# A change to a kernel

A Trainium2 kernel in raw Bass. Each change is traced through the code before it is run; then its result is given, and at the end why.

## The inputs

From the reference program:

~~~python
D_MODEL = 1024
BATCH = 1
SEQ = 256
DEPTH = 2
DEC_BATCH = 8
DEC_SEQ = 4
PAST_LEN = 1024
PAGE_SIZE = 128
HEAD_DIM = 64
N_HEADS_A = D_MODEL // (2 * HEAD_DIM)
N_HEADS_B = D_MODEL // (2 * HEAD_DIM)
W_A = N_HEADS_A * HEAD_DIM
W_B = N_HEADS_B * HEAD_DIM
MIX_WIDTH = W_A + W_B
SPLITS = (W_A, 2 * W_A, 3 * W_A, 3 * W_A + W_B, 3 * W_A + 2 * W_B)
DILATED_BRANCHES = ((128, 1), (512, 4), (2048, 16))
MAX_WINDOW = 2048
Q_BLOCK = 128
D_FF = 2816
N_EXPERTS = 8
TOP_K = 2
D_FF_EXPERT = 3584
N_DENSE = (DEPTH + 1) // 2
N_MOE = DEPTH // 2
DEEPNORM_ALPHA = (2 * DEPTH) ** 0.25
DEEPNORM_BETA = (8 * DEPTH) ** -0.25
SB_BIAS_INIT = -7.0
LN_EPS = 1e-5
RMS_EPS = 1e-6
kernel_name = 'hybrid_dilated_stickbreaking_decode_step'
~~~

The reference program's inputs, by name, type and shape:

~~~text
x_prompt: float32 [1, 256, 1024]
x_sample: float32 [8, 4, 1024]
cache_sb_k: float32 [2, 80, 128, 8, 64]
cache_sb_v: float32 [2, 80, 128, 8, 64]
cache_swa_k: float32 [2, 8, 1024, 8, 64]
cache_swa_v: float32 [2, 8, 1024, 8, 64]
page_table: int32 [8, 8]
w_in: float32 [2, 1024, 3072]
sb_bias: float32 [2, 8]
g_mix_a: float32 [2, 512]
g_mix_b: float32 [2, 512]
w_o: float32 [2, 1024, 1024]
ln_mix_g: float32 [2, 1024]
ln_mix_b: float32 [2, 1024]
ln_ffn_g: float32 [2, 1024]
ln_ffn_b: float32 [2, 1024]
w_gate: float32 [1, 1024, 2816]
w_up: float32 [1, 1024, 2816]
w_down: float32 [1, 2816, 1024]
w_router: float32 [1, 1024, 8]
we_gate: float32 [1, 8, 1024, 3584]
we_up: float32 [1, 8, 1024, 3584]
we_down: float32 [1, 8, 3584, 1024]
~~~

## The kernel

This version passes the check below. Parts that the changes do not touch are left out, as marked.

~~~python
from contextlib import ExitStack
import numpy as np
import concourse.bass as bass
from concourse import mybir
F32 = mybir.dt.float32
I32 = mybir.dt.int32
ALU = mybir.AluOpType
ACT = mybir.ActivationFunctionType
AX = mybir.AxisListType.X
P = 128
D = 1024
KD = D // P
SEQ, NS, DEC = 256, 8, 4
LAYERS = 2
HEADS, HD = 8, 64
HP = HEADS // 2
WID = HEADS * HD
PAST, PAGE = 1024, 128
PAGES = PAST // PAGE
SAMPLE = NS * DEC
ROWS = (P, P, SAMPLE)
T = len(ROWS)
TOK = SEQ + SAMPLE
FF, FFE, EXPERTS = 2816, 3584, 8
CH = 512
FPC = CH // P
SLOT = KD * CH
NSLOT = 7
TOP_K = 2
ITEM = 128
PASSES = -(-TOK // ITEM)
ITEMS = TOP_K * TOK // ITEM + EXPERTS
SPARSE = 512
SWA_TILES = 5
SWA_KEYS = SWA_TILES * P
KTILES = PAGES + SWA_TILES
GSEQ = P // SAMPLE
GROUPS = NS // GSEQ
SCALE = HD ** -0.5
ALPHA = (2 * LAYERS) ** 0.25
LN_EPS, RMS_EPS = 1e-5, 1e-6
BIG = 1e34
NEG = -1e30
BRANCHES = ((128, 1), (512, 4), (2048, 16))
def position_tables():
    def ln_count(dist):
        n = sum((dist % d == 0) & (dist <= w) for w, d in BRANCHES)
        return np.where((dist >= 0) & (n > 0), np.log(np.maximum(n, 1)), NEG)
# ... lines 49 to 62 left out
    def by_group(a):
        a = a.transpose(2, 0, 1, 3, 4).reshape(GROUPS, P, SAMPLE)
        return a.transpose(1, 0, 2)
    tok = np.arange(P)[:, None, None] + P * np.arange(T)[None, :, None]
    one = np.ones((1, 1, EXPERTS))
    tabs = {
        "distance": dist, "ln_branches": ln_count(dist), "strict_mask": np.where(dist > 0, 0.0, NEG),
        "past_bias": np.tile(past.reshape(HEADS * DEC, SWA_KEYS), (P // (HEADS * DEC), 1)),
# ... lines 71 to 73 left out
        == np.arange(SAMPLE)[None, None, :],
# ... lines 75 to 82 left out
class Steps:
    def __init__(self, eng, sem):
        self.eng, self.sem, self.n, self.base = eng, sem, 0, None
    def value(self):
        return self.n if self.base is None else self.base + self.n
    def go(self, ins):
        self.n += 1
        ins.then_inc(self.sem, 1)
    def did(self, ins):
        self.go(ins)
        self.eng.wait_ge(self.sem, self.value())
PROJ_SLOTS = ((2, 3, 4, 5, 6, 0), (6, 1, 0, 2, 3, 4))
WO_SLOTS = ((1, 0), (1, 0))
CYCLE = ((2, 3, 4, 5, 6, 1, 0), (2, 3, 4, 5, 6, 1, 0))
DENSE_CHUNKS = [(c, min(FPC, FF // P - FPC * c)) for c in range(-(-FF // CH))]
DENSE_F = FF // P
DOWN_WHOLE = len(DENSE_CHUNKS) - 2
MOE_CHUNKS = FFE // CH
MOE_F = FFE // P
UNITS_Q, UNITS_KV = FPC, T
PROJ_UNITS = 2 * UNITS_Q + 4 * UNITS_KV
def attention_order():
    heads = {s: [2 * s, 2 * s + 1] for s in range(GSEQ)}
    heads.update({5: [8, 9, 10], 6: [11, 12, 13], 7: [14, 15]})
    steps = []
    woven = {(5, 4): [("turn", 0), ("value", 0)], (6, 0): [("value", 1)], (6, 8): [("value", 2)],
             (7, 6): [("value", 3)], (7, 9): [("select", 0)]}
    for s in range(NS):
        mine = heads.get(s, [])
        gap = {2: 6, 3: 4}.get(len(mine))
        for j in range(KTILES):
            if mine and j % gap == 0 and 0 < j // gap <= len(mine):
                steps.append(("probs", mine[j // gap - 1]))
            steps += woven.get((s, j), [])
            steps.append(("key", s, j))
            if mine and j % gap == 0 and j // gap < len(mine):
                steps.append(("score", mine[j // gap]))
        if s % GSEQ == GSEQ - 1:
            steps.append(("weigh", s // GSEQ))
    steps += [("turn", 1)] + [("value", s) for s in range(4, NS)] + [("select", 1)]
    return steps
ORDER = attention_order()
HEAD_ORDER = [(1, h) for h in range(HEADS)] + [(0, h) for h in range(HEADS)]
UNITS_OF = {"key": 1, "probs": 1, "turn": 4}
UNIT_AT, ATT_UNITS = {}, 0
for _step in ORDER:
    UNIT_AT[_step] = ATT_UNITS
    ATT_UNITS += UNITS_OF.get(_step[0], 0)
VALUES_AT = [0] * GSEQ + [1, 0] * (GSEQ // 2)
LAST_THERE = [max((x for x in range(s) if VALUES_AT[x] == VALUES_AT[s]), default=None) for s in range(NS)]
HALF = PAGES // 2
OUT_UNITS = 2 * (NS + GROUPS)
def out_unit(L, s):
    return OUT_UNITS * L + 2 * (s + s // GSEQ)
ITEM_LOADS = 3 * MOE_CHUNKS
def hybrid_decode_step(nc, ins, outs):
    y_p, y_s, sbk_p, sbv_p, sbk_s, sbv_s, swk_p, swv_p, swk_s, swv_s = outs
    ctx = ExitStack()
    with ctx:
        def sb(name, shape, dt=F32):
            return ctx.enter_context(nc.sbuf_tensor(name, shape, dt))
        def sem(name):
            return ctx.enter_context(nc.semaphore(name))
        ring = sb("ring", [P, NSLOT * SLOT])
        xT = sb("xT", [P, KD * TOK])
# ... lines 148 to 156 left out
        sb_probT = sb("sb_probT", [P, PAGES + 1, P])
        swa_probT = sb("swa_probT", [P, SWA_TILES + 1, P])
        own_head = sb("own_head", [P, HEADS])
        token_of = sb("token_of", [P, GROUPS, SAMPLE])
# ... lines 161 to 165 left out
        dstat = sb("dstat", [P, 4])
        pages = sb("pages", [1, NS * PAGES], I32)
        plan = sb("plan", [1, ITEMS + 2], I32)
        psum = ctx.enter_context(nc.psum_tensor("psum", [P, 8 * CH], F32))
        def bank(b, n=1):
            return psum[:, b * CH:(b + n) * CH]
        xTv = xT[:, :].rearrange("p (k t) -> p k t", k=KD)
        kv = kv_or_h[:, 0:T * 4 * WID].rearrange("p (t g f) -> p t g f", t=T, g=4)
# ... lines 174 to 178 left out
        probs = xT[:, 0:PAST + SAMPLE]
        keeps = xT[:, PAST + SAMPLE:2 * (PAST + SAMPLE) + 1]
        own_o = keeps[:, 0:2 * WID].rearrange("p (m d) -> p m d", m=2)
        att, att_at = ring[:, 2 * SLOT:7 * SLOT], [0]
        def take_att(*shape):
            n = int(np.prod(shape))
            v = att[:, att_at[0]:att_at[0] + n]
            att_at[0] += n
            assert att_at[0] <= 5 * SLOT
            return v.rearrange("p (a b) -> p a b", b=shape[-1]) if len(shape) > 1 else v
        k_half = [take_att(PAGES // 2, WID) for _ in range(3)]
        k_swa = take_att(SWA_TILES, WID)
        v_sb = [take_att(PAGES, WID), att[:, 0:PAGES * WID].rearrange("p (a b) -> p a b", b=WID)]
        v_swa = [take_att(SWA_TILES, WID), k_swa]
        kstage = take_att(4, WID)
        swa_s = take_att(SWA_KEYS + SAMPLE)
# ... lines 195 to 207 left out
        NI = ITEMS + 1
        def rows_of(where, at, n, m):
            return where[:, at:at + n * m].rearrange("p (t e) -> p t e", t=n)
# ... lines 211 to 223 left out
        tp_full, tp_free = sem("transposes_done"), sem("transposes_copied")
# ... lines 225 to 229 left out
        vsb_in, vswa_in = ([sem(f"{name}{a}") for a in range(2)] for name in ("vsb_in", "vswa_in"))
        qblk_ready = sem("qblk_ready")
        d_scored, sb_exped, swa_taken = sem("dec_scored"), sem("sb_exponentials"), sem("swa_scores_taken")
        sb_new_masked, swa_exped = sem("sb_new_masked"), sem("swa_exponentials")
        sb_weights, swa_weights = sem("sb_weights"), sem("swa_weights")
        d_o, d_ocopied = sem("dec_o_done"), sem("dec_o_copied")
# ... lines 236 to 248 left out
        act_step, dve_step, dve_tail = sem("act_step"), sem("dve_step"), sem("dve_tail")
        KHALF_USES = [len(range(a, 2 * NS, 3)) for a in range(3)]
        DENSE_GU = 2 * DENSE_F
        tp_at = {}
        u = 0
        for L in range(LAYERS):
# ... lines 255 to 259 left out
        def slot_view(s, k=KD):
            return ring[:, s * SLOT:(s + 1) * SLOT].rearrange("p (k f) -> p k f", k=k)
        stream = []
        used = [None] * NSLOT
        def chunk(key, slot, src, shape_k, freed):
            loads[slot] += 1
            stream.append((key, slot, src, shape_k, used[slot], loads[slot]))
            used[slot] = freed
        for L in range(LAYERS):
# ... lines 269 to 293 left out
        def item_slot(n):
            return CYCLE[1][n % NSLOT]
        def item_loaded(eng, n, i):
            s = item_slot(n)
            eng.wait_ge(w_loaded[s], 16 * 3 * i + 16 * (moe_base[s] + n // NSLOT + 1))
        def arrived(eng, key):
            s, v = loaded_at[key]
            eng.wait_ge(w_loaded[s], v)
            return slot_view(s, FPC if key[1] == "d" else KD)
        def projection_used(L, slot):
            c = PROJ_SLOTS[L].index(slot)
            return proj_done, PROJ_UNITS * L + sum(UNITS_KV if x % 3 else UNITS_Q for x in range(c + 1))
        def page_numbers(eng, first_page, n):
            return [eng.value_load(pages[0:1, first_page + j:first_page + j + 1],
                                   min_val=0, max_val=ins["cache_sb_k"].shape[1] - 1) for j in range(n)]
        def load_pages(eng, L, dst, name, loaded, numbers):
            cache = ins[name][L].rearrange("b n h d -> b n (h d)")
            for j, page in enumerate(numbers):
                eng.dma_start(dst[:, j, :], cache[bass.ds(page, 1), :, :].rearrange("o p f -> (o p) f"))\
                   .then_inc(loaded, 16)
        def load_window(eng, L, dst, name, loaded, s):
            seq = ins[name][L, s].rearrange("n h d -> n (h d)")
            near = seq[SPARSE:PAST, :].rearrange("(p c) f -> p c f", c=SWA_TILES - 1)
            eng.dma_start(dst[:, 0:SWA_TILES - 1, :], near).then_inc(loaded, 16)
            far = seq[0:SPARSE, :].rearrange("(a b) f -> a b f", b=16)
            for b in range(DEC):
                eng.dma_start(dst[32 * b:32 * b + 32, SWA_TILES - 1, :], far[:, b, :]).then_inc(loaded, 16)
        block = ctx.enter_context(nc.Block())
        @block.sync
        def _(sp):
            def tab(dst, name):
                sp.dma_start(dst, ins[name]).then_inc(tables_in, 16)
# ... lines 326 to 329 left out
            def load(n):
                key, slot, src, k, freed, _ = stream[n]
                if freed:
                    sp.wait_ge(*freed)
                w = src.shape[-1] if k == KD else None
                dst = slot_view(slot, k)
                dst = dst[:, :, 0:w] if k == KD else dst[:, 0:src.shape[1], :]
                sp.dma_start(dst, src).then_inc(w_loaded[slot], 16)
            names = {key: n for n, (key, *_) in enumerate(stream)}
            for n in range(6):
# ... lines 340 to 350 left out
            for L in range(LAYERS):
                if L == 1:
                    for c in range(6):
                        load(names[L, "proj", c])
                for c in range(2):
                    load(names[L, "wo", c])
                def unit_done(step):
                    return tp_at[L, "att"] + UNIT_AT[step] + 1
                def load_half(n, numbers):
                    if n >= 3:
                        sp.wait_ge(tp_full, unit_done(("key", (n - 3) // 2, 4 * ((n - 3) % 2) + 3)))
                    load_pages(sp, L, k_half[n % 3], "cache_sb_k", khalf_in[n % 3], numbers)
                sp.wait_ge(tables_in, 16 * 11)
                numbers = page_numbers(sp, 0, HALF)
                for s in range(NS):
# ... lines 366 to 371 left out
                    if s:
                        sp.wait_ge(tp_full, unit_done(("key", s - 1, KTILES - 1)))
                    else:
                        sp.wait_ge(*projection_used(L, 3))
                        sp.wait_ge(*projection_used(L, 4))
                    load_window(sp, L, k_swa, "cache_swa_k", kswa_in, s)
                for s in range(NS):
                    if VALUES_AT[s] == 1:
                        last = LAST_THERE[s]
                        sp.wait_ge(*((d_o, out_unit(L, last) + 1) if last is not None
                                     else (tp_full, unit_done(("key", NS - 1, PAGES - 1)))))
                        load_pages(sp, L, v_sb[1], "cache_sb_v", vsb_in[1], numbers)
                        later = [x for x in range(s + 1, NS) if VALUES_AT[x] == 1]
                        if later:
                            numbers = page_numbers(sp, PAGES * later[0], PAGES)
                        sp.wait_ge(*((d_o, out_unit(L, last) + 2) if last is not None
                                     else (tp_full, unit_done(("key", NS - 1, KTILES - 1)))))
                        load_window(sp, L, v_swa[1], "cache_swa_v", vswa_in[1], s)
                sp.wait_ge(d_o, OUT_UNITS * (L + 1))
                sp.wait_ge(tp_full, tp_at[L, "merge"])
                for a, name in enumerate(("ln_mix_g", "ln_mix_b")):
                    sp.dma_start(ln_gb[:, a, :], ins[name][L].partition_broadcast(P)).then_inc(ln_in, 16)
# ... lines 394 to 424 left out
            def item_expert(i):
                return sp.value_load(plan[0:1, bass.ds(i + 1, 1)], min_val=0, max_val=EXPERTS - 1)
# ... lines 427 to 444 left out
        def _(pool):
            copies = [(src[L].rearrange("b n h d -> b (n h d)"), dst[L].rearrange("b n h d -> b (n h d)"), b)
                      for L in range(LAYERS)
                      for src, dst in ((ins["cache_swa_k"], swk_s), (ins["cache_swa_v"], swv_s)) for b in range(NS)]
            def shift(done, value):
                src, dst, b = copies.pop(0)
                n = (PAST - DEC) * WID
                pool.wait_ge(done, value)
                pool.dma_start(dst[b, 0:n].rearrange("(a c) -> a c", a=240),
                               src[b, DEC * WID:PAST * WID].rearrange("(a c) -> a c", a=240)).then_inc(shifted, 16)
            for L in range(LAYERS):
                for n in range(6):
                    shift(proj_done, PROJ_UNITS * L + 7 + 2 * n)
                pool.wait_ge(proj_free, PROJ_UNITS * (L + 1))
                if L == 0:
                    pool.wait_ge(tables_in, 16 * 11)
                for g, (prompt, sample) in enumerate(((swk_p, None), (swv_p, None), (sbk_p, sbk_s), (sbv_p, sbv_s))):
                    for t in range(2):
# ... lines 463 to 468 left out
                numbers = page_numbers(pool, 0, PAGES)
                for s in here:
                    if s:
                        pool.wait_ge(d_o, out_unit(L, LAST_THERE[s]) + 1)
                    load_pages(pool, L, v_sb[0], "cache_sb_v", vsb_in[0], numbers)
                    if s != here[-1]:
                        numbers = page_numbers(pool, PAGES * here[here.index(s) + 1], PAGES)
                    if s:
                        pool.wait_ge(d_o, out_unit(L, LAST_THERE[s]) + 2)
                    load_window(pool, L, v_swa[0], "cache_swa_v", vswa_in[0], s)
                    if s == 0:
                        for g, dst in enumerate((swk_s, swv_s)):
                            for b in range(NS):
                                pool.dma_start(dst[L, b, PAST - DEC:PAST].rearrange("t h d -> t (h d)"),
                                               kv[DEC * b:DEC * b + DEC, 2, g, :]).then_inc(stored_win, 16)
                if L == 0:
                    for n in range(11):
# ... lines 486 to 488 left out
            while copies:
                shift(e_gu, 4 * len(copies))
            pool.wait_ge(stored_kv, 16 * LAYERS * 10)
            pool.wait_ge(stored_win, 16 * LAYERS * 2 * NS)
            pool.wait_ge(shifted, 16 * LAYERS * 2 * NS)
        @block.tensor
        def _(pe):
            def transpose_unit(u, parts, dst):
                if u >= 2:
                    pe.wait_ge(tp_free, u - 1)
                for o, src in zip(dst(bank(u % 2)), parts):
                    last = pe.transpose(o, src, ident[0:src.shape[0], 0:src.shape[0]])
                last.then_inc(tp_full, 1)
            def token_to_feature(u, src):
                for t, ready in enumerate(src):
                    ready(t)
                    r = ROWS[t]
                    for g in range(2):
                        transpose_unit(u + 2 * t + g, [src_tok[0:r, t, (4 * g + j) * P:(4 * g + j + 1) * P] for j in range(4)],
                                       lambda b: [b[:, j * r:(j + 1) * r] for j in range(4)])
# ... lines 509 to 512 left out
            for L in range(LAYERS):
# ... lines 514 to 540 left out
                def bank6_free(scores, outputs):
                    if n0 + scores:
                        pe.wait_ge(masked, n0 + scores)
                    if n0 + outputs:
                        pe.wait_ge(o_copied, n0 + outputs)
                def head_scores(n):
                    m, h = HEAD_ORDER[n]
                    rows = slice(HD * (h % 2), HD * (h % 2) + HD)
                    k = HP * m + h // 2
                    bank6_free(n, n)
                    b = bank(6)
                    pe.matmul(b[:, 0:P], qT[rows, k, 0:P], kT[rows, k, 0:P], start=True, stop=True)
                    pe.matmul(b[:, P:3 * P], qT[rows, k, P:SEQ], kT[rows, k, 0:SEQ], start=True, stop=True)\
                        .then_inc(scored, 1)
# ... lines 555 to 567 left out
                def keys_scored(s, j):
                    pe.wait_ge(tp_free, units + UNIT_AT["key", s, j] + 1)
                    m = 1 if j < PAGES else 0
                    at = 2 * CH + j * P if j < PAGES else 4 * CH + (j - PAGES) * P
                    rows = slice(SAMPLE * (s % GSEQ), SAMPLE * (s % GSEQ) + SAMPLE)
                    stage = kstage[:, (KTILES * s + j) % 4, :]
                    for a in range(HP):
                        last = pe.matmul(psum[rows, at:at + P], qblk[s % 2][:, m, a * SAMPLE:(a + 1) * SAMPLE],
                                         stage[:, a * P:(a + 1) * P], start=a == 0, stop=a == HP - 1)
                    last.then_inc(d_scored, 1)
                def new_keys_scored(s):
                    rows = slice(SAMPLE * (s % GSEQ), SAMPLE * (s % GSEQ) + SAMPLE)
                    for m in (1, 0):
                        at = 5 * CH + P + SAMPLE * m
                        for a in range(HP):
                            last = pe.matmul(psum[rows, at:at + SAMPLE], qblk[s % 2][:, m, a * SAMPLE:(a + 1) * SAMPLE],
                                             kT[:, HP * m + a, SEQ:TOK], start=a == 0, stop=a == HP - 1)
                    last.then_inc(d_scored, 1)
                def key_tile(s, j):
                    g = s // GSEQ
                    if j == 0:
                        pe.wait_ge(qblk_ready, B + s + 1)
                    if j in (0, PAGES // 2):
                        n = 2 * s + j // 4
                        pe.wait_ge(khalf_in[n % 3], 64 * (KHALF_USES[n % 3] * L + n // 3 + 1))
                    if j == PAGES:
                        pe.wait_ge(kswa_in, 16 * 5 * (B + s + 1))
                    src = k_half[(2 * s + j // 4) % 3][:, j % 4, :] if j < PAGES else k_swa[:, j - PAGES, :]
                    transpose_unit(units + UNIT_AT["key", s, j], [src[:, a * P:(a + 1) * P] for a in range(HP)],
                                   lambda b: [b[:, a * P:(a + 1) * P] for a in range(HP)])
                    if j == 1 and s % GSEQ == 0 and (g or L):
                        pe.wait_ge(sb_exped, 2 * (GROUPS * L + g))
                    if j == PAGES + 1 and s % GSEQ == 0 and (g or L):
                        pe.wait_ge(swa_taken, GROUPS * L + g)
                    if j:
                        keys_scored(s, j - 1)
                    if j == KTILES - 1:
                        keys_scored(s, j)
                        new_keys_scored(s)
                def turn(g):
                    u = units + UNIT_AT["turn", g]
                    pe.wait_ge(sb_weights, GROUPS * L + g + 1)
                    for a in range(2):
                        transpose_unit(u + a, [probs[:, (4 * a + j) * P:(4 * a + j + 1) * P] for j in range(4)],
                                       lambda b: [b[:, j * P:(j + 1) * P] for j in range(4)])
                    pe.wait_ge(swa_weights, GROUPS * L + g + 1)
                    transpose_unit(u + 2, [swa_s[:, j * P:(j + 1) * P] for j in range(4)],
                                   lambda b: [b[:, j * P:(j + 1) * P] for j in range(4)])
                    transpose_unit(u + 3, [swa_s[:, 4 * P:5 * P], swa_s[:, SWA_KEYS:SWA_KEYS + SAMPLE],
                                           probs[:, PAST:PAST + SAMPLE]],
                                   lambda b: [b[:, 0:P], b[0:SAMPLE, P:2 * P], b[0:SAMPLE, 2 * P:3 * P]])
                def out_quadrant(n):
                    if n >= 4:
                        pe.wait_ge(d_ocopied, n - 3)
                    return bank(7)[SAMPLE * (n % 4):SAMPLE * (n % 4) + SAMPLE, :]
                def value(s):
                    if s % GSEQ == 0:
                        pe.wait_ge(tp_free, units + UNIT_AT["turn", s // GSEQ] + 4)
                    cols = slice(SAMPLE * (s % GSEQ), SAMPLE * (s % GSEQ) + SAMPLE)
                    where = VALUES_AT[s]
                    n = out_unit(L, s)
                    uses = VALUES_AT.count(where) * L + VALUES_AT[:s + 1].count(where)
                    for m, count, v, pT, vnew, loaded in (
                            (1, PAGES, v_sb[where], sb_probT, kv[0:SAMPLE, 2, 3, :], (vsb_in[where], 16 * PAGES * uses)),
                            (0, SWA_TILES, v_swa[where], swa_probT, kv[0:SAMPLE, 2, 1, :], (vswa_in[where], 16 * 5 * uses))):
                        pe.wait_ge(*loaded)
                        o = out_quadrant(n)
                        n += 1
                        for j in range(count):
                            pe.matmul(o, pT[:, j, cols], v[:, j, :], start=j == 0, stop=False)
                        last = pe.matmul(o, pT[0:SAMPLE, count, cols], vnew, start=False, stop=True)
                        last.then_inc(d_o, 1)
                def select(g):
                    n = out_unit(L, GSEQ * (g + 1)) - 2
                    pe.wait_ge(d_ocopied, n)
                    for a, m in enumerate((1, 0)):
                        pe.matmul(out_quadrant(n + a), token_of[:, g, :], own_o[:, m, :], start=True, stop=True)\
                          .then_inc(d_o, 1)
                for step in ORDER:
                    if step[0] == "score":
# ... lines 648 to 650 left out
                    elif step[0] == "key":
                        key_tile(step[1], step[2])
                    elif step[0] == "turn":
                        turn(step[1])
                    elif step[0] == "value":
                        value(step[1])
                    elif step[0] == "select":
                        select(step[1])
                pe.wait_ge(d_ocopied, OUT_UNITS * (L + 1))
                src_tok = o_or_acc
                token_to_feature(tp_at[L, "merge"], [lambda t: pe.wait_ge(rms_scaled, T * L + t + 1)] * T)
                pe.wait_ge(tp_free, tp_at[L, "mix"])
                w_o = [arrived(pe, (L, "wo", c)) for c in range(2)]
                for t in range(T):
# ... lines 665 to 670 left out
                src_tok = x_tok
                token_to_feature(tp_at[L, "mix"], [lambda t: pe.wait_ge(ln_done, 2 * T * L + t + 1)] * T)
                pe.wait_ge(tp_free, tp_at[L, "mix"] + 6)
                pe.wait_ge(wo_added, 6 * (L + 1))
                if L == 0:
# ... lines 676 to 687 left out
                    def down(f, w, t):
                        for h in range(2):
                            last = pe.matmul(bank(2 + 2 * t + h)[0:ROWS[t], :], hT[:, f, t * P:t * P + ROWS[t]],
                                             w[:, f % FPC, h * CH:(h + 1) * CH], start=f == 0, stop=f == DENSE_F - 1)
                        return last
# ... lines 693 to 720 left out
            def gather(value):
                pe.wait_ge(pick_ready, value)
                for g in range(2):
                    for j in range(4):
                        k = 4 * g + j
                        for t in range(T):
                            last = pe.matmul(bank(g)[:, j * ITEM:(j + 1) * ITEM],
                                             x_tok[0:ROWS[t], t, k * P:(k + 1) * P], pick[0:ROWS[t], t, :],
                                             start=t == 0, stop=t == T - 1)
                    last.then_inc(gathered, 1)
# ... lines 731 to 780 left out
        def _(act):
            st = Steps(act, act_step)
            def copy_unit(u, dst, src, scale=None):
                act.wait_ge(tp_full, u + 1)
                act.copy(dst, src(bank(u % 2))).then_inc(tp_free, 1)
# ... lines 786 to 800 left out
            for L in range(LAYERS):
# ... lines 802 to 809 left out
                def head_exponentials(n):
                    m, h = HEAD_ORDER[n]
                    act.wait_ge(masked, n0 + n + 1)
                    if m == 0:
                        for q, cols in enumerate((slice(0, P), slice(P, 3 * P))):
                            last = act.activation(head_e[:, cols], head_e[:, cols], ACT.Exp, bias=stat[:, q:q + 1],
                                                  accum_out=stat[:, 2 + q:3 + q])
                    else:
                        last = act.activation(head_e, head_e, ACT.Exp, bias=sb_bias[:, L, h:h + 1])
                    last.then_inc(expd, 1)
                def weigh(g):
                    act.wait_ge(d_scored, (KTILES + 1) * (B + GSEQ * (g + 1)))
                    act.activation(probs[:, 0:PAST], bank(2, 2), ACT.Exp, bias=sb_bias_rows[:, L:L + 1], scale=SCALE)\
                        .then_inc(sb_exped, 1)
                    act.wait_ge(sb_new_masked, GROUPS * L + g + 1)
                    act.activation(probs[:, PAST:PAST + SAMPLE], probs[:, PAST:PAST + SAMPLE], ACT.Exp,
                                   bias=sb_bias_rows[:, L:L + 1]).then_inc(sb_exped, 1)
                    act.wait_ge(swa_taken, GROUPS * L + g + 1)
                    act.activation(swa_s, swa_s, ACT.Exp, bias=dstat[:, 0:1], accum_out=dstat[:, 1:2]).then_inc(swa_exped, 1)
                for step in ORDER:
                    u = units + UNIT_AT[step]
# ... lines 831 to 842 left out
                    elif step[0] == "weigh":
                        weigh(step[1])
                    elif step[0] == "turn":
                        if step[1] or L:
                            act.wait_ge(d_o, out_unit(L, GSEQ * step[1]))
                        for a, dst in enumerate((sb_probT[:, 0:4, :], sb_probT[:, 4:8, :], swa_probT[:, 0:4, :])):
                            copy_unit(u + a, dst, lambda b: b.rearrange("p (j q) -> p j q", j=4))
                        act.wait_ge(tp_full, u + 4)
                        b = bank((u + 3) % 2)
                        act.copy(swa_probT[:, 4, :], b[:, 0:P])
                        act.copy(swa_probT[0:SAMPLE, 5, :], b[0:SAMPLE, P:2 * P])
                        act.copy(sb_probT[0:SAMPLE, 8, :], b[0:SAMPLE, 2 * P:3 * P]).then_inc(tp_free, 1)
                for t in range(T):
                    r = ROWS[t]
                    if t == 0:
                        act.wait_ge(o_copied, n0 + 2 * HEADS)
                    if t == 2:
                        act.wait_ge(d_ocopied, OUT_UNITS * (L + 1))
                    for m in range(2):
                        st.did(act.activation(mean_sq_out[0:r, :], o_or_acc[0:r, t, m * WID:(m + 1) * WID], ACT.Square,
# ... lines 863 to 866 left out
                def ln_roots(base):
                    for t in range(T):
                        act.wait_ge(var_ready, base + t + 1)
                        act.activation(norm[0:ROWS[t], t, 23:24], norm[0:ROWS[t], t, 22:23], ACT.Sqrt).then_inc(ln_root, 1)
# ... lines 871 to 883 left out
            def copy_gathered(i):
                for g in range(2):
                    act.wait_ge(gathered, 2 * i + (g + 1))
                    act.copy(xg[:, 4 * g:4 * g + 4, :], bank(g).rearrange("p (k s) -> p k s", k=4)).then_inc(gather_copied, 1)
# ... lines 888 to 906 left out
        def _(v):
# ... lines 908 to 921 left out
            for L in range(LAYERS):
# ... lines 923 to 939 left out
                def queries(s):
                    if s >= 2:
                        v.wait_ge(d_scored, (KTILES + 1) * (B + s - 1))
                    for m in range(2):
                        for u in range(2):
                            rows = slice(HD * u, HD * u + HD)
                            dst = qblk[s % 2][rows, m, 4 * u:4 * u + 124].rearrange("p (a x) -> p a x", x=4)[:, ::10, :]
                            last = v.tensor_copy(dst, qT[rows, HP * m:HP * m + HP, SEQ + DEC * s:SEQ + DEC * (s + 1)])
                            if (m, u) == (1, 1):
                                last.then_inc(qblk_ready, 1)
                            else:
                                st.go(last)
# ... lines 952 to 994 left out
                def take(n):
                    m, h = HEAD_ORDER[n]
                    v.wait_ge(pv_done, n0 + n + 1)
                    b = bank(6)[:, 384:512]
                    o = o_or_acc[:, 0:2, m * WID + h * HD:m * WID + (h + 1) * HD]
                    if m == 0:
                        st.go(v.tensor_scalar(o[:, 0, :], b[:, 0:HD], stat[:, 4:5], None, ALU.mult))
                        v.tensor_scalar(o[:, 1, :], b[:, HD:2 * HD], stat[:, 5:6], None, ALU.mult).then_inc(o_copied, 1)
                    else:
                        v.tensor_copy(o, b.rearrange("p (t d) -> p t d", t=2)).then_inc(o_copied, 1)
                    v.wait_ge(o_copied, n0 + n + 1)
                def weigh(g):
                    v.wait_ge(d_scored, (KTILES + 1) * (B + GSEQ * (g + 1)))
                    v.scalar_tensor_tensor(probs[:, PAST:PAST + SAMPLE], bank(5)[:, P + SAMPLE:P + 2 * SAMPLE], SCALE,
                                           new_bias[:, 1, g, :], ALU.mult, ALU.add).then_inc(sb_new_masked, 1)
                    st.go(v.scalar_tensor_tensor(swa_s[:, 0:SWA_KEYS], psum[:, 4 * CH:4 * CH + SWA_KEYS], SCALE,
                                                 past_bias[:, :], ALU.mult, ALU.add))
                    st.did(v.scalar_tensor_tensor(swa_s[:, SWA_KEYS:], bank(5)[:, P:P + SAMPLE], SCALE,
                                                  new_bias[:, 0, g, :], ALU.mult, ALU.add))
                    v.reduce_max(dstat[:, 0:1], swa_s, AX, negate=True).then_inc(swa_taken, 1)
                    v.wait_ge(sb_exped, 2 * (W + g + 1))
                    e, keep = probs, keeps[:, 0:PAST + SAMPLE]
                    st.go(v.memset(keeps[:, PAST + SAMPLE:], 1.0))
                    st.did(v.tensor_scalar(keep, e, BIG, 1.0, ALU.min, ALU.add))
                    st.did(v.reciprocal(keep, keep))
                    st.did(v.scalar_tensor_tensor(e, e, BIG, keep, ALU.min, ALU.mult))
                    st.did(v.tensor_tensor_scan(keep[:, ::-1], keep[:, ::-1], keep[:, ::-1], 1.0, ALU.mult, ALU.min))
                    v.tensor_tensor(e, e, keeps[:, 1:], ALU.mult).then_inc(sb_weights, 1)
                    v.wait_ge(swa_exped, W + g + 1)
                    st.did(v.reciprocal(dstat[:, 2:3], dstat[:, 1:2]))
                    v.tensor_scalar(swa_s, swa_s, dstat[:, 2:3], None, ALU.mult).then_inc(swa_weights, 1)
                def take_values(s):
                    rows = slice(SAMPLE * (s % GSEQ), SAMPLE * (s % GSEQ) + SAMPLE)
                    for a, m in enumerate((1, 0)):
                        n = out_unit(L, s) + a
                        v.wait_ge(d_o, n + 1)
                        o = bank(7)[SAMPLE * (n % 4):SAMPLE * (n % 4) + SAMPLE, :]
                        v.tensor_tensor(own_o[rows, m, :].rearrange("p (h d) -> p h d", h=HEADS),
                                        o.rearrange("p (h d) -> p h d", h=HEADS),
                                        own_head[rows, :, None].to_broadcast([SAMPLE, HEADS, HD]), ALU.mult)\
                         .then_inc(d_ocopied, 1)
                def select(g):
                    for a, m in enumerate((1, 0)):
                        n = out_unit(L, GSEQ * (g + 1)) - 2 + a
                        v.wait_ge(d_o, n + 1)
                        o = bank(7)[SAMPLE * (n % 4):SAMPLE * (n % 4) + SAMPLE, :]
                        dst = o_or_acc[0:SAMPLE, 2, m * WID:(m + 1) * WID]
                        if g == 0:
                            v.tensor_copy(dst, o).then_inc(d_ocopied, 1)
                        else:
                            v.tensor_tensor(dst, dst, o, ALU.add).then_inc(d_ocopied, 1)
                queries(0)
                for step in ORDER:
# ... lines 1048 to 1054 left out
                    elif step[0] == "weigh":
                        weigh(step[1])
                    elif step[0] == "value":
                        take_values(step[1])
                    elif step[0] == "select":
                        select(step[1])
                for t in range(T):
                    r = ROWS[t]
                    n = norm[0:r, t, :]
                    v.wait_ge(act_step, 2 * T * L + 2 * (t + 1))
                    v.tensor_scalar(n[:, 2:4], n[:, 0:2], 1.0 / WID, RMS_EPS, ALU.mult, ALU.add).then_inc(sq_done, 1)
                    v.wait_ge(rms_root, T * L + t + 1)
                    st.did(v.reciprocal(n[:, 18:20], n[:, 4:6]))
# ... lines 1068 to 1074 left out
                for t in range(T):
                    for c in range(2):
                        r = ROWS[t]
                        v.wait_ge(wo_done, 2 * T * L + 2 * t + c + 1)
                        x = x_tok[0:r, t, c * CH:(c + 1) * CH]
                        v.scalar_tensor_tensor(x, x, ALPHA, bank(2 + 2 * t + c)[0:r, :], ALU.mult, ALU.add).then_inc(wo_added, 1)
                    v.wait_ge(wo_added, 2 * T * L + 2 * t + 2)
                    layer_norm(t, 2 * T * L, 64 * L + 32, st)
# ... lines 1083 to 1109 left out
            def make_pick(rank, steps):
                for t in range(T):
                    last = v.tensor_scalar(pick[0:ROWS[t], t, :], slot_number[0:ROWS[t], :], rank(t), None, ALU.is_equal)
                    if t < T - 1:
                        steps.go(last)
                last.then_inc(pick_ready, 1)
# ... lines 1116 to 1151 left out
            def every_item(x):
                return x.unsqueeze(1).to_broadcast([P, NI, EXPERTS])
# ... lines 1154 to 1169 left out
            K = 2 + 3 * MOE_CHUNKS
# ... lines 1171 to 1201 left out
_OUTS = [(1, 256, 1024), (8, 4, 1024),
         (2, 1, 256, 8, 64), (2, 1, 256, 8, 64), (2, 8, 4, 8, 64), (2, 8, 4, 8, 64),
         (2, 1, 256, 8, 64), (2, 1, 256, 8, 64), (2, 8, 1024, 8, 64), (2, 8, 1024, 8, 64)]
def kernel(**inputs):
# ... lines 1206 to 1215 left out
    inputs["sb_bias_rows"] = _np.tile(_np.repeat(inputs["sb_bias"], 4, axis=1), 4).T
    for name, a in list(inputs.items()) + list(position_tables().items()):
        a = _np.ascontiguousarray(a)
        arrays[f"in_{name}"] = a
        ins[name] = nc.dram_tensor(f"in_{name}", a.shape, _mybir.dt.from_np(a.dtype), kind="ExternalInput").ap()
    outs = [nc.dram_tensor(f"out_{i}", shape, _mybir.dt.float32, kind="ExternalOutput").ap()
# ... lines 1222 to 1226 left out
~~~

## The check

Each version is built for the chip and then run in the instruction-level simulator with its race detector on. The run must end, and the outputs must be finite and agree with the reference within bounds. A version can fail by a data race, a semaphore race, a deadlock, NaN or inf, wrong values, a read of memory that it has not written, or a refusal by the build. The simulator fills memory that was never written with NaN and refuses most reads of bytes that still belong to an earlier tile.

## Change 1, to the kernel above

~~~diff
--- before.py
+++ after.py
@@ -105,8 +105,9 @@
     heads = {s: [2 * s, 2 * s + 1] for s in range(GSEQ)}
     heads.update({5: [8, 9, 10], 6: [11, 12, 13], 7: [14, 15]})
     steps = []
-    woven = {(5, 4): [("turn", 0), ("value", 0)], (6, 0): [("value", 1)], (6, 8): [("value", 2)],
-             (7, 6): [("value", 3)], (7, 9): [("select", 0)]}
+    woven = {at: [("value", s, 0), ("value", s, 1)] for s, at in enumerate(((5, 4), (6, 0), (6, 8), (7, 6)))}
+    woven[5, 4] = [("turn", 0, 0), ("turn", 0, 1)] + woven[5, 4]
+    woven[7, 9] = [("select", 0)]
     for s in range(NS):
         mine = heads.get(s, [])
         gap = {2: 6, 3: 4}.get(len(mine))
@@ -119,21 +120,25 @@
                 steps.append(("score", mine[j // gap]))
         if s % GSEQ == GSEQ - 1:
             steps.append(("weigh", s // GSEQ))
-    steps += [("turn", 1)] + [("value", s) for s in range(4, NS)] + [("select", 1)]
+    steps += [("turn", 1, 0), ("value", 4, 0), ("value", 5, 0), ("turn", 1, 1), ("value", 4, 1), ("value", 5, 1)]
+    steps += [("value", s, m) for s in range(6, NS) for m in range(2)] + [("select", 1)]
     return steps
 ORDER = attention_order()
 HEAD_ORDER = [(1, h) for h in range(HEADS)] + [(0, h) for h in range(HEADS)]
-UNITS_OF = {"key": 1, "probs": 1, "turn": 4}
+UNITS_OF = {"key": 1, "probs": 1}
 UNIT_AT, ATT_UNITS = {}, 0
 for _step in ORDER:
     UNIT_AT[_step] = ATT_UNITS
-    ATT_UNITS += UNITS_OF.get(_step[0], 0)
+    ATT_UNITS += 2 + _step[2] if _step[0] == "turn" else UNITS_OF.get(_step[0], 0)
 VALUES_AT = [0] * GSEQ + [1, 0] * (GSEQ // 2)
 LAST_THERE = [max((x for x in range(s) if VALUES_AT[x] == VALUES_AT[s]), default=None) for s in range(NS)]
 HALF = PAGES // 2
-OUT_UNITS = 2 * (NS + GROUPS)
-def out_unit(L, s):
-    return OUT_UNITS * L + 2 * (s + s // GSEQ)
+OUT_AT, OUT_UNITS = {}, 0
+for _step in ORDER:
+    OUT_AT[_step] = OUT_UNITS
+    OUT_UNITS += {"value": 1, "select": 2}.get(_step[0], 0)
+def out_unit(L, *step):
+    return OUT_UNITS * L + OUT_AT[step]
 ITEM_LOADS = 3 * MOE_CHUNKS
 def hybrid_decode_step(nc, ins, outs):
     y_p, y_s, sbk_p, sbv_p, sbk_s, sbv_s, swk_p, swv_p, swk_s, swv_s = outs
@@ -352,8 +357,6 @@
                 if L == 1:
                     for c in range(6):
                         load(names[L, "proj", c])
-                for c in range(2):
-                    load(names[L, "wo", c])
                 def unit_done(step):
                     return tp_at[L, "att"] + UNIT_AT[step] + 1
                 def load_half(n, numbers):
@@ -375,16 +378,19 @@
                         sp.wait_ge(*projection_used(L, 3))
                         sp.wait_ge(*projection_used(L, 4))
                     load_window(sp, L, k_swa, "cache_swa_k", kswa_in, s)
+                    if s == 0:
+                        for c in range(2):
+                            load(names[L, "wo", c])
                 for s in range(NS):
                     if VALUES_AT[s] == 1:
                         last = LAST_THERE[s]
-                        sp.wait_ge(*((d_o, out_unit(L, last) + 1) if last is not None
+                        sp.wait_ge(*((d_o, out_unit(L, "value", last, 1) + 1) if last is not None
                                      else (tp_full, unit_done(("key", NS - 1, PAGES - 1)))))
                         load_pages(sp, L, v_sb[1], "cache_sb_v", vsb_in[1], numbers)
                         later = [x for x in range(s + 1, NS) if VALUES_AT[x] == 1]
                         if later:
                             numbers = page_numbers(sp, PAGES * later[0], PAGES)
-                        sp.wait_ge(*((d_o, out_unit(L, last) + 2) if last is not None
+                        sp.wait_ge(*((d_o, out_unit(L, "value", last, 0) + 1) if last is not None
                                      else (tp_full, unit_done(("key", NS - 1, KTILES - 1)))))
                         load_window(sp, L, v_swa[1], "cache_swa_v", vswa_in[1], s)
                 sp.wait_ge(d_o, OUT_UNITS * (L + 1))
@@ -469,12 +475,12 @@
                 numbers = page_numbers(pool, 0, PAGES)
                 for s in here:
                     if s:
-                        pool.wait_ge(d_o, out_unit(L, LAST_THERE[s]) + 1)
+                        pool.wait_ge(d_o, out_unit(L, "value", LAST_THERE[s], 1) + 1)
                     load_pages(pool, L, v_sb[0], "cache_sb_v", vsb_in[0], numbers)
                     if s != here[-1]:
                         numbers = page_numbers(pool, PAGES * here[here.index(s) + 1], PAGES)
                     if s:
-                        pool.wait_ge(d_o, out_unit(L, LAST_THERE[s]) + 2)
+                        pool.wait_ge(d_o, out_unit(L, "value", LAST_THERE[s], 0) + 1)
                     load_window(pool, L, v_swa[0], "cache_swa_v", vswa_in[0], s)
                     if s == 0:
                         for g, dst in enumerate((swk_s, swv_s)):
@@ -604,44 +610,43 @@
                     if j == KTILES - 1:
                         keys_scored(s, j)
                         new_keys_scored(s)
-                def turn(g):
-                    u = units + UNIT_AT["turn", g]
-                    pe.wait_ge(sb_weights, GROUPS * L + g + 1)
-                    for a in range(2):
-                        transpose_unit(u + a, [probs[:, (4 * a + j) * P:(4 * a + j + 1) * P] for j in range(4)],
+                def turn(g, m):
+                    u = units + UNIT_AT["turn", g, m]
+                    pe.wait_ge(sb_weights if m else swa_weights, GROUPS * L + g + 1)
+                    src, new = (probs, PAST) if m else (swa_s, SWA_KEYS)
+                    for a in range(2 if m else 1):
+                        transpose_unit(u + a, [src[:, (4 * a + j) * P:(4 * a + j + 1) * P] for j in range(4)],
                                        lambda b: [b[:, j * P:(j + 1) * P] for j in range(4)])
-                    pe.wait_ge(swa_weights, GROUPS * L + g + 1)
-                    transpose_unit(u + 2, [swa_s[:, j * P:(j + 1) * P] for j in range(4)],
-                                   lambda b: [b[:, j * P:(j + 1) * P] for j in range(4)])
-                    transpose_unit(u + 3, [swa_s[:, 4 * P:5 * P], swa_s[:, SWA_KEYS:SWA_KEYS + SAMPLE],
-                                           probs[:, PAST:PAST + SAMPLE]],
-                                   lambda b: [b[:, 0:P], b[0:SAMPLE, P:2 * P], b[0:SAMPLE, 2 * P:3 * P]])
+                    if m:
+                        transpose_unit(u + 2, [probs[:, new:new + SAMPLE]], lambda b: [b[0:SAMPLE, 0:P]])
+                    else:
+                        transpose_unit(u + 1, [swa_s[:, 4 * P:5 * P], swa_s[:, new:new + SAMPLE]],
+                                       lambda b: [b[:, 0:P], b[0:SAMPLE, P:2 * P]])
                 def out_quadrant(n):
                     if n >= 4:
                         pe.wait_ge(d_ocopied, n - 3)
                     return bank(7)[SAMPLE * (n % 4):SAMPLE * (n % 4) + SAMPLE, :]
-                def value(s):
+                def value(s, m):
                     if s % GSEQ == 0:
-                        pe.wait_ge(tp_free, units + UNIT_AT["turn", s // GSEQ] + 4)
+                        pe.wait_ge(tp_free, units + UNIT_AT["turn", s // GSEQ, m] + 2 + m)
                     cols = slice(SAMPLE * (s % GSEQ), SAMPLE * (s % GSEQ) + SAMPLE)
                     where = VALUES_AT[s]
-                    n = out_unit(L, s)
                     uses = VALUES_AT.count(where) * L + VALUES_AT[:s + 1].count(where)
-                    for m, count, v, pT, vnew, loaded in (
-                            (1, PAGES, v_sb[where], sb_probT, kv[0:SAMPLE, 2, 3, :], (vsb_in[where], 16 * PAGES * uses)),
-                            (0, SWA_TILES, v_swa[where], swa_probT, kv[0:SAMPLE, 2, 1, :], (vswa_in[where], 16 * 5 * uses))):
-                        pe.wait_ge(*loaded)
-                        o = out_quadrant(n)
-                        n += 1
-                        for j in range(count):
-                            pe.matmul(o, pT[:, j, cols], v[:, j, :], start=j == 0, stop=False)
-                        last = pe.matmul(o, pT[0:SAMPLE, count, cols], vnew, start=False, stop=True)
-                        last.then_inc(d_o, 1)
+                    if m:
+                        count, v, pT, vnew = PAGES, v_sb[where], sb_probT, kv[0:SAMPLE, 2, 3, :]
+                        pe.wait_ge(vsb_in[where], 16 * PAGES * uses)
+                    else:
+                        count, v, pT, vnew = SWA_TILES, v_swa[where], swa_probT, kv[0:SAMPLE, 2, 1, :]
+                        pe.wait_ge(vswa_in[where], 16 * 5 * uses)
+                    o = out_quadrant(out_unit(L, "value", s, m))
+                    for j in range(count):
+                        pe.matmul(o, pT[:, j, cols], v[:, j, :], start=j == 0, stop=False)
+                    pe.matmul(o, pT[0:SAMPLE, count, cols], vnew, start=False, stop=True).then_inc(d_o, 1)
                 def select(g):
-                    n = out_unit(L, GSEQ * (g + 1)) - 2
+                    n = out_unit(L, "select", g)
                     pe.wait_ge(d_ocopied, n)
-                    for a, m in enumerate((1, 0)):
-                        pe.matmul(out_quadrant(n + a), token_of[:, g, :], own_o[:, m, :], start=True, stop=True)\
+                    for m in range(2):
+                        pe.matmul(out_quadrant(n + m), token_of[:, g, :], own_o[:, m, :], start=True, stop=True)\
                           .then_inc(d_o, 1)
                 for step in ORDER:
                     if step[0] == "score":
@@ -651,9 +656,9 @@
                     elif step[0] == "key":
                         key_tile(step[1], step[2])
                     elif step[0] == "turn":
-                        turn(step[1])
+                        turn(step[1], step[2])
                     elif step[0] == "value":
-                        value(step[1])
+                        value(step[1], step[2])
                     elif step[0] == "select":
                         select(step[1])
                 pe.wait_ge(d_ocopied, OUT_UNITS * (L + 1))
@@ -843,15 +848,19 @@
                     elif step[0] == "weigh":
                         weigh(step[1])
                     elif step[0] == "turn":
-                        if step[1] or L:
-                            act.wait_ge(d_o, out_unit(L, GSEQ * step[1]))
-                        for a, dst in enumerate((sb_probT[:, 0:4, :], sb_probT[:, 4:8, :], swa_probT[:, 0:4, :])):
-                            copy_unit(u + a, dst, lambda b: b.rearrange("p (j q) -> p j q", j=4))
-                        act.wait_ge(tp_full, u + 4)
-                        b = bank((u + 3) % 2)
-                        act.copy(swa_probT[:, 4, :], b[:, 0:P])
-                        act.copy(swa_probT[0:SAMPLE, 5, :], b[0:SAMPLE, P:2 * P])
-                        act.copy(sb_probT[0:SAMPLE, 8, :], b[0:SAMPLE, 2 * P:3 * P]).then_inc(tp_free, 1)
+                        g, m = step[1:]
+                        if g or L:
+                            act.wait_ge(d_o, out_unit(L, *step))
+                        if m:
+                            for a in range(2):
+                                copy_unit(u + a, sb_probT[:, 4 * a:4 * a + 4, :], lambda b: b.rearrange("p (j q) -> p j q", j=4))
+                            copy_unit(u + 2, sb_probT[0:SAMPLE, 8, :], lambda b: b[0:SAMPLE, 0:P])
+                        else:
+                            copy_unit(u, swa_probT[:, 0:4, :], lambda b: b.rearrange("p (j q) -> p j q", j=4))
+                            act.wait_ge(tp_full, u + 2)
+                            b = bank((u + 1) % 2)
+                            act.copy(swa_probT[:, 4, :], b[:, 0:P])
+                            act.copy(swa_probT[0:SAMPLE, 5, :], b[0:SAMPLE, P:2 * P]).then_inc(tp_free, 1)
                 for t in range(T):
                     r = ROWS[t]
                     if t == 0:
@@ -1015,29 +1024,28 @@
                     v.wait_ge(sb_exped, 2 * (W + g + 1))
                     e, keep = probs, keeps[:, 0:PAST + SAMPLE]
                     st.go(v.memset(keeps[:, PAST + SAMPLE:], 1.0))
-                    st.did(v.tensor_scalar(keep, e, BIG, 1.0, ALU.min, ALU.add))
+                    st.go(v.tensor_scalar(keep, e, BIG, 1.0, ALU.min, ALU.add))
+                    v.wait_ge(swa_exped, W + g + 1)
+                    st.did(v.reciprocal(dstat[:, 2:3], dstat[:, 1:2]))
+                    v.tensor_scalar(swa_s, swa_s, dstat[:, 2:3], None, ALU.mult).then_inc(swa_weights, 1)
                     st.did(v.reciprocal(keep, keep))
                     st.did(v.scalar_tensor_tensor(e, e, BIG, keep, ALU.min, ALU.mult))
                     st.did(v.tensor_tensor_scan(keep[:, ::-1], keep[:, ::-1], keep[:, ::-1], 1.0, ALU.mult, ALU.min))
                     v.tensor_tensor(e, e, keeps[:, 1:], ALU.mult).then_inc(sb_weights, 1)
-                    v.wait_ge(swa_exped, W + g + 1)
-                    st.did(v.reciprocal(dstat[:, 2:3], dstat[:, 1:2]))
-                    v.tensor_scalar(swa_s, swa_s, dstat[:, 2:3], None, ALU.mult).then_inc(swa_weights, 1)
-                def take_values(s):
+                    v.wait_ge(sb_weights, W + g + 1)
+                def quadrant(n):
+                    v.wait_ge(d_o, n + 1)
+                    return bank(7)[SAMPLE * (n % 4):SAMPLE * (n % 4) + SAMPLE, :]
+                def take_values(s, m):
                     rows = slice(SAMPLE * (s % GSEQ), SAMPLE * (s % GSEQ) + SAMPLE)
-                    for a, m in enumerate((1, 0)):
-                        n = out_unit(L, s) + a
-                        v.wait_ge(d_o, n + 1)
-                        o = bank(7)[SAMPLE * (n % 4):SAMPLE * (n % 4) + SAMPLE, :]
-                        v.tensor_tensor(own_o[rows, m, :].rearrange("p (h d) -> p h d", h=HEADS),
-                                        o.rearrange("p (h d) -> p h d", h=HEADS),
-                                        own_head[rows, :, None].to_broadcast([SAMPLE, HEADS, HD]), ALU.mult)\
-                         .then_inc(d_ocopied, 1)
+                    o = quadrant(out_unit(L, "value", s, m))
+                    v.tensor_tensor(own_o[rows, m, :].rearrange("p (h d) -> p h d", h=HEADS),
+                                    o.rearrange("p (h d) -> p h d", h=HEADS),
+                                    own_head[rows, :, None].to_broadcast([SAMPLE, HEADS, HD]), ALU.mult)\
+                     .then_inc(d_ocopied, 1)
                 def select(g):
-                    for a, m in enumerate((1, 0)):
-                        n = out_unit(L, GSEQ * (g + 1)) - 2 + a
-                        v.wait_ge(d_o, n + 1)
-                        o = bank(7)[SAMPLE * (n % 4):SAMPLE * (n % 4) + SAMPLE, :]
+                    for m in range(2):
+                        o = quadrant(out_unit(L, "select", g) + m)
                         dst = o_or_acc[0:SAMPLE, 2, m * WID:(m + 1) * WID]
                         if g == 0:
                             v.tensor_copy(dst, o).then_inc(d_ocopied, 1)
@@ -1055,7 +1063,7 @@
                     elif step[0] == "weigh":
                         weigh(step[1])
                     elif step[0] == "value":
-                        take_values(step[1])
+                        take_values(step[1], step[2])
                     elif step[0] == "select":
                         select(step[1])
                 for t in range(T):
~~~

### Trace

1. The hunks, in order.
- `attention_order`: each "turn" and "value" step splits by m (0 = window, 1 = paged). The tail becomes turn(1,0), value(4,0), value(5,0), turn(1,1), value(4,1), value(5,1), then 6 and 7.
- Unit tables: a turn takes `2 + m` transposes. `OUT_AT` numbers outputs along `ORDER`, and `out_unit` takes a step.
- Sync queue: the "wo" loads move behind sequence 0's key window, and the `d_o` waits are renamed.
- Pool queue: the `d_o` waits are renamed.
- TensorE: `turn(g, m)`, `value(s, m)` and `select` use banks 0, 1 and 7, `tp_full`, `tp_free`, `d_o`.
- ScalarE: the copies into `sb_probT` and `swa_probT` split by m.
- VectorE: the window normalisation moves into the paged chain, a wait on `sb_weights` is added, and `take_values` is per m.

2. Unit numbers. `ATT_UNITS += 2 + _step[2] if _step[0] == "turn" else ...` parses as one conditional: 2 for m=0, 3 for m=1. A group goes from 4 units to 5, so a layer gains 2 and the bank parity after attention is kept. TensorE m=0 issues u (four parts) and u+1; m=1 issues u, u+1 and u+2. ScalarE m=0 runs `copy_unit(u)`, then waits `tp_full, u + 2` and increments once; m=1 makes three `copy_unit` calls. Increments match. The lines that fill `tp_at` are left out; the names used around them still come from the shared table.

3. Transpose shapes. The m=1 last part is `probs[:, 1024:1056]`, [128,32], written to `b[0:SAMPLE, 0:P]`, [32,128], and copied to `sb_probT[0:SAMPLE, 8, :]`. The m=0 last unit fills columns 0:128 and 32 rows of 128:256, both copied to tiles 4 and 5. Every byte read was written by that unit. The operands stay SBUF to PSUM for TensorE and PSUM to SBUF for ScalarE, so they are legal.

4. Output numbers by hand. Group 0: value(0,0)=0, (0,1)=1, ... (3,1)=7, select 8 and 9. Group 1: (4,0)=10, (5,0)=11, (4,1)=12, (5,1)=13, (6,0)=14, (6,1)=15, (7,0)=16, (7,1)=17, select 18 and 19. `OUT_UNITS` is 20 as before. TensorE and VectorE both walk `ORDER`, so increments of `d_o` and `d_ocopied` meet these numbers. `quadrant(n)` waits `n + 1`; `out_quadrant` waits `d_ocopied, n - 3`, which is copy n-4 of that same quadrant. For n=12: quadrant 0, wait 9, output 8 copied. Both selects use n+m for m on both engines, so the reversed m order agrees.

5. Could bank 7 collide? The Trainium skill's PSUM page keys collisions and zero regions by bank × 32-partition quadrant. Each output covers exactly one quadrant and step 4's waits alternate writer and reader, so a `start` clears only its own quadrant.

6. Probability buffers being overwritten early. ScalarE waits `d_o, out_unit(L, *step)`: turn(1,0) needs 10, so all group 0 reads of `swa_probT` are done; turn(1,1) needs 12, past every group 0 read of `sb_probT`. In layer 1, turn(0,0) and turn(0,1) need 20. TensorE issues value(4,0) and value(5,0), outputs 10 and 11, before turn(1,1), so the wait for 12 can be met. Those values need only turn(1,0)'s copies, through `tp_free ... + 2 + m` = 2, and value(4,1) waits for 3. Value(5,m) follows value(4,m) on TensorE, which waited already.

7. Does the tail deadlock over loads? `VALUES_AT` is [0,0,0,0,1,0,1,0]. Pool loads sequence 5 after (3,1), number 7, and (3,0), number 6. Sequence 7's pages wait for (5,1), d_o 14. Sync loads sequence 6 after (4,1), d_o 13, then after (4,0), which is 11 and already met. Value(5,0) needs sequence 5's window, loaded independently of group 1 outputs. Value(6,0) comes after (4,1). Value(4,0) needs `v_swa[1]`, whose load waits only on the last keys. No cycle. Counts: sequence 5 in layer 0 has uses 5, `vswa_in` 16*5*5, the fifth window of slot 0; sequence 6 has uses 2 of slot 1. Each value names the matching semaphore.

8. VectorE reordering. `st.go(tensor_scalar(keep...))` has no own wait, then `st.did(v.reciprocal(dstat...))` waits the step total, which includes the memset and that `tensor_scalar`. So `reciprocal(keep, keep)` reads finished data. The scale of `swa_s` reads `dstat[:, 2:3]` after the same wait, as the vector page's warning on same-engine reads requires. The number of step increments is unchanged (go replaces did), so later step totals are unmoved.

9. Does the earlier wait on `swa_exped` lock? ScalarE's `weigh` needs `d_scored`, `sb_new_masked` and `swa_taken`, all raised by VectorE or TensorE before this point; the two `sb_exped` increments precede `swa_exped` on ScalarE. It closes.

10. `own_o` aliases `keeps` columns 0:1024. Value(4,0) now depends on window weights alone, so could `take_values(4, 0)` overwrite `keeps` while the last paged product reads `keeps[:, 1:]`? The new `v.wait_ge(sb_weights, W + g + 1)` follows that product and closes it. W's definition is left out; its use beside `sb_exped, 2 * (W + g + 1)`, against TensorE's `2 * (GROUPS * L + g)`, fits GROUPS*L. TensorE turn(1,1) reads `probs`, columns 0:1056 of `xT`; `keeps` starts at 1056, so no overlap.

11. Group 1's `weigh` over group 0's data. `keeps` was read by TensorE's select(0); VectorE's select(0) waited `d_o` past it. `swa_s` and `probs` were read by turn(0,0) and turn(0,1), which precede the final `d_scored` increments on TensorE, where matmuls complete in program order. `weigh(1)` waits for those.

12. The moved "wo" loads. Slots 1 and 0 lie outside `att`, slots 2 to 6. Per-slot load order is kept: layer 1's projections in slots 1 and 0 still go first. Did the old wait shield the key loads? In layer 0 slot 0 is projection chunk 5, the last, so the old wait covered everything. The window keeps its own `projection_used` waits on slots 3 and 4. `k_half[0]` and `k_half[1]` lie in slot 2; the lines before their first load are left out. In layer 1 the old wo waits reached only chunks 1 and 2, while slot 2 is chunk 3, so the earlier wait could not have covered slot 2 there either; a separate wait must stand in the unprinted lines, and whether it is limited to one layer cannot be seen. `k_half[2]`, in slot 3, is sequence 1's first half if loaded in sequence order, after the slot 3 wait.

13. Does the later wo load block? Its freed wait is on projection units, which need no key tile. TensorE's mixer waits by `arrived`, so lateness costs only time.

14. Forecast. No fault is found in the printed lines. The riskiest new access is `take_values(4, 0)` over `keeps`, closed by the wait on `sb_weights`; the residual doubt is the unprinted slot 2 guard of step 12. A pass is expected.

Verdict before the run: it passes the check (chance of passing: 86 in 100).

### Result

The version passed the check.

## Why change 1 passed

A near version failed with a data race:

~~~text
RaceCondition: Single-core race (core 0)
WRITE(xT) without proper synchronization with prior op READ(xT) which is DVE instruction #248, but this WRITE is only synchronized with DVE instructions through #247.
Prior Instruction I-11363 : DVE TensorTensor wait:S[dve_step]>=154 out=[dt.float32@xT_set:[[2304, 128], [1, 1056]]] in=[dt.float32@xT_set:[[2304, 128], [1, 1056]], dt.float32@xT_set+1057:[[2304, 128], [1, 1056]]] op=AluOpType.mult  update:S[sb_weights]++1
[cut]
~~~

From that version to this one:

~~~diff
--- before.py
+++ after.py
@@ -1033,4 +1033,5 @@
                     st.did(v.tensor_tensor_scan(keep[:, ::-1], keep[:, ::-1], keep[:, ::-1], 1.0, ALU.mult, ALU.min))
                     v.tensor_tensor(e, e, keeps[:, 1:], ALU.mult).then_inc(sb_weights, 1)
+                    v.wait_ge(sb_weights, W + g + 1)
                 def quadrant(n):
                     v.wait_ge(d_o, n + 1)
~~~

The place most easily broken is `own_o`, which is `keeps[:, 0:2 * WID]`, columns 1056 to 2079 of `xT`. The paged product `v.tensor_tensor(e, e, keeps[:, 1:], ALU.mult)` reads columns 1057 to 2112.

Before the change every value followed a turn that waited on `sb_weights`, so `d_o` carried that order back to VectorE. Now the tail runs `("turn", 1, 0), ("value", 4, 0)`, and turn(1, 0) waits on `swa_weights`, raised before the product. The `d_o` wait in `quadrant` therefore no longer covers the product.

The near version lacks only `v.wait_ge(sb_weights, W + g + 1)`. Its message names the product, with an input at `xT_set+1057` and `S[sb_weights]++1`, as the unsynchronized read. Coverage through #247 fits the scan that `st.did` waited for just before. The message does not print the writer; it is likely `take_values(4, 0)`.

The deciding rule follows from the message if the writer is that VectorE instruction: even one VectorE instruction after another needs a wait when it overwrites what the first reads. The added wait supplies it. What the near version does on a chip is not run. The vector page says a held successor waits for all earlier Vector instructions but others start earlier, and its measured stale cases are read-after-write, so harm from this write-after-read is not shown. In the printed lines `take_values(4, 0)` reads bank 7 from partition 64 after VectorE last read PSUM from partition 0, so by that page's model it would be held.

The trace in hindsight. The forecast was right, by the right cause: step 10 found the overlap and the closing wait.

Two statements are too strong. Step 6, "need only turn(1,0)'s copies": value(4, 0) also waits on `vswa_in[1]` and, as output 10, on `d_ocopied` 7; value(5, 0) waits on `vswa_in[0]` and `d_ocopied` 8. Step 10, "depends on window weights alone", omits the same waits. None of them covers the product, so the finding stands.

Step 10 inferred W from its uses; step 2 leaned on the left-out `tp_at` lines; step 12 inferred an unprinted guard for slot 2. Step 13 also stated the `freed` waits of the wo loads from left-out lines, and slot 1 holds no projection chunk in layer 0, so its claim is not shown for that load. The pass shows no checker fault from these, without revealing the lines.

To carry over. When an output step is split so that part of it can start before another chain ends, check aliased buffers for reads that the old, wider wait had ordered, a read and a write on one engine included.
